# Transformer layer: two attention kinds, output gate, output projection, embedding gate

A Trainium2 kernel in Tile, and a series of changes to it. Each change is traced through the code, then its result is given.

The `start` phase loads the activations, splits them into `hi` and `lo` F32R parts kept in `act`, accumulates squares for the RMS norm and runs the first two projection units. Each further unit goes through `dense`, which streams weight tiles through `wload`, accumulates in a `dn` PSUM tile and evacuates it scaled by `rstd`. Attention work lives in generators that `step()` advances between matmuls, in first-in order per queue. The gate and output products then work on quarters of the matrices, with partial sums in `st_u` and `st_v`, staging tiles in `ar`, and intermediate results in DRAM tiles such as `c11_d` and `og_d`. Tile orders the engines by tracking reads and writes of each tile, and grants a tile a slot only when the earlier holder has been released.

## The inputs

The reference program's inputs, by name, type and shape:

~~~text
x: float32 [1, 1024, 2048]
p: float32 [1, 1, 1024, 256]
g_pre: float32 [1, 2048]
w_in: float32 [1, 2048, 7184]
w_a2: float32 [1, 16, 512]
b_a: float32 [1, 512]
g_gla_head: float32 [1, 256]
w_out: float32 [1, 2048, 2048]
g_post: float32 [1, 2048]
w_ple_gate: float32 [1, 2048, 2048]
b_ple_gate: float32 [1, 2048]
w_ple_proj: float32 [1, 256, 2048]
~~~

## The kernel

This version passes the check below. Parts that the changes do not touch are left out, as marked.

~~~python
from collections import deque
import functools
import heapq
import itertools
import numpy as np
import concourse.bass as bass
from concourse import mybir
from concourse._compat import with_exitstack
F32 = mybir.dt.float32
F32R = mybir.dt.float32r
U8 = mybir.dt.uint8
U16 = mybir.dt.uint16
AF = mybir.ActivationFunctionType
ALU = mybir.AluOpType
P = 128
D = 2048
T = 1024
HT = 512
KT = D // P
HALVES = (0, 1)
GLA_HEADS = 4
SB_HEADS = 8
DK = 128
TAU = 16.0
EPS = 1e-6
PLE = 256
LEVELS = (64, 32, 16, 8, 4, 2, 1)
OFF_GQ, OFF_GK, OFF_GV, OFF_GG, OFF_LR = 0, 512, 1024, 2048, 3072
OFF_SQ, OFF_SK, OFF_SV, OFF_SG = 3088, 4112, 5136, 6160
def unit_offsets():
    offs = []
    for h in range(GLA_HEADS):
        offs += [OFF_GK + P * h, OFF_GQ + P * h, OFF_GV + 2 * P * h, OFF_GV + 2 * P * h + P]
    for h in range(SB_HEADS):
        offs += [OFF_SK + P * h, OFF_SQ + P * h, OFF_SV + P * h]
    return offs
RATE_GLA = 1.0
W0, W1, W2 = 3, 6, 1
RATE_SB = 0.9
W3 = 10
V_MID, V_END, VW = ("X", "X"), ("E", "E"), 3
L1, L2, PERIOD = 8, 8, 5
W = 2 * HT
KP = KT // 2
RATE_BG = 0.5
RATE_TAIL = 1.1
LAST_11 = 4
PACE_QKV, PACE_TAIL = 15, 4
@with_exitstack
def layer(ctx, tc, xT, w_in, w_gate, w_lr, w_a2, b_a, g_pre, g_head, w_out, g_post,
          w_g, b_g, w_p, pT, ident, masks, sel_in, out):
    nc = tc.nc
    V, A, G, PE = nc.vector, nc.scalar, nc.gpsimd, nc.tensor
    dma = nc.sync.dma_start
    dma2 = nc.sync.dma_start
    const = ctx.enter_context(tc.tile_pool(name="const", bufs=1))
    def gap(pool, n):
        pool.tile([P, n // 4], F32, name=f"gap{len(gaps)}")
        gaps.append(n)
    gaps = []
    gap(const, 128)
    act = ctx.enter_context(tc.tile_pool(name="act", bufs=1))
    top = ctx.enter_context(tc.tile_pool(name="top", bufs=1, side="right"))
    gap(top, 224)
    w_open = tc.tile_pool(name="w", bufs=4, side="right")
    wpool = w_open.__enter__()
    dram = ctx.enter_context(tc.tile_pool(name="dram", bufs=1, space=bass.MemoryType.DRAM))
    psum = ctx.enter_context(tc.tile_pool(name="psum", bufs=1, space=bass.MemoryType.PSUM))
    serial = [0]
    def nm(base):
        serial[0] += 1
        return f"{base}_{serial[0]}"
    def ps(tag):
        bufs = {"dn": 4, "z": 2, "t": 1, "o": 1}[tag]
        return psum.tile([P, HT], F32, tag=tag, name=nm(tag), bufs=bufs)
    def load_const(ap, dt=F32):
        t = const.tile(list(ap.shape), dt, name=nm("c"))
        dma(t, ap)
        return t
    def mm(o, lhsT, rhs, start, stop):
        PE.matmul(o, lhsT, rhs, start=start, stop=stop)
    def f(t):
        return t.bitcast(F32)
    A.preload_act_table_set("natural_log_exp_and_others")
    gpre_s = load_const(g_pre)
    gap(const, 192)
    ones_r = const.tile([P, P], F32R, name="ones_r")
    def split(hi, lo, src, eng=None):
        A.activation(hi, src, AF.Copy)
        (eng or V).tensor_tensor(lo, src, f(hi), op=ALU.subtract)
    def raw_tile():
        return wpool.tile([P, HT], F32, tag="raw", name=nm("raw"), bufs=2)
# ... lines 93 to 95 left out
    def wload(src):
        n = src.shape[-1]
        with tc.high_priority(offset=700):
            raw = new_raw[turn_raw[0] % len(new_raw)]()
            turn_raw[0] += 1
            hi = wpool.tile([P, HT], F32R, tag="hi", name=nm("hi"))
            lo = wpool.tile([P, HT], F32R, tag="lo", name=nm("lo"))
            dma(raw[:, :n], src)
            split(hi[:, :n], lo[:, :n], raw[:, :n], lo_eng[turn_raw[0] % len(lo_eng)])
        return hi, lo
    def act_wide(hf, kp):
        return (act.tile([P, W], F32R, tag=f"h{hf}_{kp}", name=nm("ah")),
                act.tile([P, W], F32R, tag=f"l{hf}_{kp}", name=nm("al")))
    def part(t, k):
        return t[:, (k % 2) * HT:(k % 2 + 1) * HT]
    def parts(pairs):
        return [tuple(part(t, i) for t in pair) for pair in pairs for i in range(2)]
    def dense(wsrc, acts, halves, evac):
        out_ps = {hf: ps("dn") for hf in halves}
        for q in range(KT // 4):
            hi, lo = wload(wsrc[q])
            for kk in range(4):
                k = 4 * q + kk
                sl = slice(kk * P, (kk + 1) * P)
                for hf in halves:
                    ah, al = acts[hf][k]
                    mm(out_ps[hf], hi[:, sl], ah, k == 0, False)
                    mm(out_ps[hf], lo[:, sl], ah, False, False)
                    mm(out_ps[hf], hi[:, sl], al, False, k == KT - 1)
                if k < KT - 1:
                    step()
        for hf in halves:
            with tc.high_priority(offset=300):
                evac(hf, out_ps[hf])
        step()
    urgent, jobs, beside = deque(), deque(), deque()
    rate = [0.0, 0.0]
    pace = [0, PACE_QKV]
    def advance(queue):
        while queue:
            if next(queue[0], None) is not None:
                return True
            queue.popleft()
        return False
    def step():
        advance(urgent)
        pace[0] += 1
        if pace[0] % pace[1] == 0:
            advance(beside)
        rate[0] += rate[1]
        while rate[0] >= 1.0:
            rate[0] -= 1.0
            advance(jobs)
    def column_sums(z, src, hi, lo):
        split(hi, lo, src)
        mm(z, ones_r, hi, True, False)
        mm(z, ones_r, lo, False, True)
    def rsqrt_mean(acc, n, dst, new):
        z = ps("z")
        column_sums(z, acc, new(F32R), new(F32R))
        a, y, t = new(), new(), new()
        V.tensor_scalar(a, z, 1.0 / n, EPS, op0=ALU.mult, op1=ALU.add)
        A.activation(y, a, AF.Ln)
        A.activation(y, y, AF.Exp, scale=-0.5)
        V.tensor_tensor(t, y, y, op=ALU.mult)
        V.tensor_tensor(t, t, a, op=ALU.mult)
        V.tensor_scalar(t, t, -0.5, 1.5, op0=ALU.mult, op1=ALU.add)
        V.tensor_tensor(dst, y, t, op=ALU.mult)
    def new_rstd(hf):
        return const.tile([P, HT], F32, tag=f"rstd{hf}", name=nm("rstd"))
    rstd = {}
    def U(n):
        return [w_in[n, q] for q in range(4)]
    x_act = {hf: [None] * KT for hf in HALVES}
    pair = {}
    acc = {}
    lr_ps = {0: ps("t"), 1: ps("o")}
    first = [{hf: ps("dn") for hf in HALVES} for _ in range(2)]
    with tc.tile_pool(name="start", bufs=1) as sp:
        ones = sp.tile([P, P], F32, name="ones")
        V.memset(ones, 1.0)
        V.tensor_copy(ones_r, ones)
        warm = ps("z")
        for _ in range(14):
            mm(warm[:, :P], ones, ones, True, True)
        lr_raw = sp.tile([P, KT, 16], F32, name="lr_raw")
        lr_w = sp.tile([P, KT, 32], F32, name="lr_w")
        dma(lr_raw, w_lr)
        G.memset(lr_w, 0.0)
        V.tensor_tensor(lr_w[:, :, :16], lr_raw,
                        gpre_s.rearrange("p (k o) -> p k o", o=1).to_broadcast([P, KT, 16]), op=ALU.mult)
        raws = {hf: [] for hf in HALVES}
        for q in range(4):
            w = [wload(w_in[n, q]) for n in range(2)]
            for kk in range(4):
                k = 4 * q + kk
                sl = slice(kk * P, (kk + 1) * P)
                for hf in HALVES:
                    raw = sp.tile([P, HT], F32, tag="xraw", name=nm("xraw"), bufs=12)
                    dma(raw, part(xT[hf, k // 2], k))
                    raws[hf].append(raw)
                    if k % 2 == 0:
                        pair[hf] = act_wide(hf, k // 2)
                    ah, al = (part(t, k) for t in pair[hf])
                    x_act[hf][k] = (ah, al)
                    A.activation(ah, raw, AF.Copy, scale=gpre_s[:, k:k + 1])
                    V.scalar_tensor_tensor(al, raw, gpre_s[:, k:k + 1], f(ah), op0=ALU.mult,
                                           op1=ALU.subtract)
                    if k == 0:
                        acc[hf] = sp.tile([P, HT], F32, name=f"acc{hf}")
                        A.activation(acc[hf], raw, AF.Square)
                    else:
                        sq = sp.tile([P, HT], F32, tag=f"sq{hf}", name=nm("sq"), bufs=2)
                        A.activation(sq, raw, AF.Square)
                        (V if hf == 0 else G).tensor_tensor(acc[hf], sq, acc[hf], op=ALU.add)
                    for n in range(2):
                        mm(first[n][hf], w[n][0][:, sl], ah, k == 0, False)
                        mm(first[n][hf], w[n][1][:, sl], ah, False, False)
                        mm(first[n][hf], w[n][0][:, sl], al, False, k == KT - 1)
                    if kk == 3:
                        for g in range(4):
                            PE.matmul(lr_ps[hf][32 * g:32 * g + 32], lr_w[:, 4 * q + g], raws[hf][4 * q + g],
                                      start=q == 0, stop=q == 3, tile_position=(0, 32 * g))
        idn, gpost_s, bg_s, ba_s, ghead_s = (load_const(a) for a in (ident, g_post, b_g, b_a, g_head))
        gap(const, 64)
        with tc.high_priority(offset=1000):
            for hf in HALVES:
                rstd[hf] = new_rstd(hf)
                rsqrt_mean(acc[hf], D, rstd[hf],
                           lambda dt=F32: sp.tile([P, HT], dt, tag="rs", name=nm("rs"), bufs=5))
    o_d = [[dram.tile([P, W], F32, name=f"o_d{kp}_{hf}") for kp in range(KP)] for hf in HALVES]
    og_d = [[dram.tile([P, W], F32, name=f"og_d{n}_{hf}") for n in range(KP)] for hf in HALVES]
    keep = ctx.enter_context(tc.tile_pool(name="keep", bufs=1, reuse_waits="tile"))
    with tc.tile_pool(name="att", bufs=1, reuse_waits="tile") as ap:
        BUFS = {"u": 12, "E": 2, "X": 2, "s": 2, "q": 1, "v": 1, "b": 1, "st": 2, "o": 1, "eb": 4}
        GLA_BUFS = {"a2": 1, "a2h": 1, "a2c": 1, "lr": 1, "kt": 1, "o2": 1, "mask": 1}
        SB_BUFS = {"E2": 2, "s2": 2}
        own = [tc.tile_pool(name="gla", bufs=1, reuse_waits="tile")]
        own.append(own[0].__enter__())
        def to_sb():
            own[0].__exit__(None, None, None)
            own[0] = tc.tile_pool(name="sb", bufs=1, reuse_waits="tile")
            own[1] = own[0].__enter__()
        def at(tag, shape=(P, HT), dt=F32):
            pool, bufs = (ap, BUFS[tag]) if tag in BUFS else (own[1], {**GLA_BUFS, **SB_BUFS}[tag])
            return pool.tile(list(shape), dt, tag=tag, name=nm(tag), bufs=bufs)
        eb_gap = []
        lrT = at("lr", dt=F32R)
        mask_s = at("mask", (P, P + 640), U8)[:, :P + 512]
        sel = at("E")
        dma(sel[:, :P + 2], sel_in)
        sel_r = at("X", (P, P), F32R)
        V.tensor_copy(sel_r, sel[:, :P])
        pick = const.tile([P, 2], F32, name="pick")
        gap(const, 224)
        V.tensor_copy(pick, sel[:, P:P + 2])
        mask_f = at("E")
        dma(mask_f, masks)
        V.tensor_copy(mask_s[:, P:], mask_f)
        V.tensor_copy(mask_s[:, :P], idn)
        def evac_plain(dst, scale=None):
            def go(hf, p):
                dst[hf] = at("u")
                if scale is None:
                    V.tensor_tensor(dst[hf], p, rstd[hf], op=ALU.mult)
                else:
                    V.scalar_tensor_tensor(dst[hf], p, scale, rstd[hf], op0=ALU.mult, op1=ALU.mult)
            return go
        def evac_turned(dst, parts):
            def go(hf, p):
                vt = at("v")
                V.tensor_tensor(vt, p, rstd[hf], op=ALU.mult)
                if parts == 1:
                    dst[hf] = at("u")
                else:
                    dst[hf] = (at("u", dt=F32R), at("u", dt=F32R))
                urgent.append(turn(vt, dst[hf], parts))
            return go
        def turn_by_dma(src, n, mid, tag):
            pl = at(mid, (P, 2 * n), U16)
            A.activation(pl.rearrange("p (two n) -> p two n", two=2),
                         src.bitcast(U16)[:, :2 * n].rearrange("p (n two) -> p two n", two=2), AF.Copy)
            tt = at(tag, (P, 2 * n), U16)
            nc.sync.dma_start(tt.rearrange("p (c t) -> p c t", t=P), pl, transpose=True)
            return tt.rearrange("p (two c t) -> p two c t", two=2, t=P)
        def turn(vt, dst, parts):
            w = turn_by_dma(vt, HT, V_MID[parts - 1], V_END[parts - 1])
            for _ in range(VW):
                yield 1
            full = dst if parts == 1 else at("o")
            V.tensor_copy(full.bitcast(U16).rearrange("p (c t two) -> p two c t", c=4, two=2), w)
            if parts == 2:
                split(*dst, full)
            yield 1
        def ch(t, c):
            return t[:, c * P:(c + 1) * P]
        def gla(h, kp, qp, vp):
# ... lines 293 to 299 left out
            S = None
            for hf in HALVES:
# ... lines 302 to 333 left out
                def cut(t, hl):
                    r = t.rearrange("p (n two h) -> p n two h", two=2, h=hl)
                    return r[:, :, 0, :], r[:, :, 1, :]
# ... lines 337 to 350 left out
                def upper(t, hl):
                    r = t.rearrange("p (c n two h) -> p c n two h", c=4, two=2, h=hl)
                    return r[:, :, :, 1, :]
                def mask(i, hl):
                    n = 64 // hl
                    m = mask_s[:, P + i * 64:P + (i + 1) * 64].rearrange("p (o n h) -> p o n h", o=1, h=hl)
                    return m.to_broadcast([P, 4, n, hl])
                def level(li, x):
                    hl = LEVELS[li]
                    z = ps("z")
                    n = P - hl
                    for c in range(4):
                        mm(z[:n, c * 64:(c + 1) * 64].rearrange("p (n h) -> p n h", h=hl), ch(x, c)[:, :n],
                           cut(ch(x, c), hl)[1], True, True)
                    V.copy_predicated(upper(sc[:n], hl), mask(li, hl)[:n],
                                      z[:n, :256].rearrange("p (c n h) -> p c n h", c=4, h=hl))
                def sums(src):
                    n = src.shape[-1]
                    hi, lo = at("X", dt=F32R), at("E", dt=F32R)
                    split(hi[:, :n], lo[:, :n], src)
                    return hi[:, :n], lo[:, :n]
                def add_up(hi, lo):
                    n = hi.shape[-1]
                    z = ps("z")
                    mm(z[:, :n], ones_r, hi, True, False)
                    mm(z[:, :n], ones_r, lo, False, True)
                    return z
                def prep_diag():
                    e = at("E")
                    V.tensor_tensor(e, k, q, op=ALU.mult)
                    return sums(e)
                def put_diag(x):
                    c4 = "p (c t) -> p c t"
                    V.copy_predicated(sc.rearrange(c4, c=4),
                                      mask_s[:, :P].rearrange(c4, c=1).to_broadcast([P, 4, P]),
                                      add_up(*x).rearrange(c4, c=4))
                def prep_one():
                    e = at("E", (P, 256))
                    b_lo, b_hi = (v[:, :, 0] for v in cut(b, 1))
                    V.tensor_tensor(e, b_hi, b_lo, op=ALU.subtract)
                    A.activation(e, e, AF.Exp, scale=1.0 / TAU)
                    V.tensor_tensor(e, e, cut(k, 1)[0][:, :, 0], op=ALU.mult)
                    V.tensor_tensor(e, e, cut(q, 1)[1][:, :, 0], op=ALU.mult)
                    return sums(e)
                def put_one(x):
                    z = add_up(*x)[:, :256].rearrange("p (c n h) -> p c n h", c=4, h=1)
                    V.copy_predicated(upper(sc, 1), mask(6, 1), z)
                def prep_two():
                    x_lo, x_hi = cut(factors(2), 2)
                    e = at("E")
                    e3 = e.rearrange("p (s n h) -> p s n h", s=2, h=2)
                    V.tensor_tensor(e3[:, 0], x_lo, x_hi, op=ALU.mult)
                    V.tensor_tensor(e3[:, 1], x_lo[:, :, ::-1], x_hi, op=ALU.mult)
                    return sums(e)
                def put_two(x):
                    z = add_up(*x).rearrange("p (s c n h) -> p s c n h", s=2, c=4, h=2)
                    V.copy_predicated(upper(sc, 2), mask(5, 2), z[:, 0])
                    V.copy_predicated(upper(sc, 2), mask(7, 2), z[:, 1])
# ... lines 409 to 428 left out
                for pr in range(2):
                    op = ps("o").rearrange("p (v t) -> p v t", v=2)
                    for c in (2 * pr, 2 * pr + 1):
# ... lines 432 to 436 left out
                        if not (hf == 1 and c == 3):
# ... lines 438 to 446 left out
                            S = S1
# ... lines 448 to 464 left out
        def sb():
# ... lines 466 to 468 left out
            def pause(n):
                for _ in range(n):
                    tick[0] += 1
                    while later and later[0][0] <= tick[0]:
                        heapq.heappop(later)[2]()
                    yield 1
            def at_tick(t, fn):
                heapq.heappush(later, (tick[0] + t, len(order), fn))
                order.append(0)
# ... lines 478 to 480 left out
            for h in range(SB_HEADS):
# ... lines 482 to 492 left out
                def query(hf, qi):
                    if (hf, qi) not in qs and qi < 4:
                        t = at("st", (P, 256), F32R)
                        split(t[:, :P], t[:, P:], ch(qp[hf], qi))
                        qs[hf, qi] = t
                    return qs.get((hf, qi))
                def scores(hf, qi, c0):
                    S = (4 * hf + qi + 1) * P
# ... lines 501 to 528 left out
                def turned(out, g, parts):
                    wt = at("v")
                    to = wt.bitcast(U16).rearrange("p (i j t two) -> p two i j t", i=2, j=2, two=2)
                    n = 0
                    for j, (w, wn) in enumerate(parts):
                        m = min(2, wn // P - 2 * g)
                        if m > 0:
                            V.tensor_copy(to[:, :, :m, j], w[:, :, 2 * g:2 * g + m])
                            n = max(n, 256 * (m - 1) + P * (j + 1))
                    wh, wl = at("s", dt=F32R), at("s2", dt=F32R)
                    split(wh[:, :n], wl[:, :n], wt[:, :n])
                    out.extend((wh, wl, n))
                def values(h, vp, accum, item, g, last, w):
                    hf, pr, c0 = item
                    if hf not in accum:
                        accum[hf] = ps("ot"[hf])
                    op, (wh, wl, n) = accum[hf], w
                    for i in range(2):
                        m = min(256, n - 256 * i)
                        reg = op[:, pr * 256:pr * 256 + m]
                        c = 2 * g + i
                        vh, vl = (ch(x, c) for x in vp[c0 // HT])
                        wi = slice(256 * i, 256 * i + m)
                        begin = c0 == HT * hf and c == 0
                        mm(reg, vh, wh[:, wi], begin, False)
                        mm(reg, vl, wh[:, wi], False, False)
                        mm(reg, vh, wl[:, wi], False, last and i == 1)
                    if last and pr == 1:
                        ot = at("o")
                        o4 = ot.rearrange("p (a j t) -> p a j t", a=2, j=2)
                        a4 = op.rearrange("p (a j t) -> p a j t", a=2, j=2)
                        for j in range(2):
                            A.activation(o4[:, :, j], a4[:, :, 1 - j], AF.Copy)
                        dma2(part(o_d[hf][4 + h // 2], h), ot)
                for item in items:
                    hf, pr, c0 = item
# ... lines 565 to 568 left out
                    for g in range(groups):
                        w = []
                        at_tick(L1 + 2 * g, functools.partial(turned, w, g, rows))
                        at_tick(L1 + L2 + 2 * g, functools.partial(
                            values, h, vp, accum, item, g, c0 == 0 and g == groups - 1, w))
                    yield from pause(PERIOD)
            while later:
                yield from pause(1)
        sb_ready = {}
        def low_rank(hf):
            rows, rest = slice(64 * hf, 64 * hf + 64), slice(64 * hf + 32, 64 * hf + 64)
            t, hi, lo = at("v"), at("s", dt=F32R), at("s", dt=F32R)
            V.tensor_tensor(t, lr_ps[hf], rstd[hf], op=ALU.mult)
            split(hi, lo, t)
            for _ in range(W3):
                yield 1
            z = ps("z")
            mm(z, sel_r, hi, True, False)
            mm(z, sel_r, lo, False, True)
            A.activation(lrT[rows], z[rows], AF.Copy)
            V.tensor_tensor(lrT[rest], z[rest], f(lrT[rest]), op=ALU.subtract)
        sx_d = {n: [dram.tile([P, W], F32, name=f"{n}x_d{i}") for i in range(4)] for n in ("S1", "S2", "S3", "S4")}
        def x_sums():
            def x_part(hf, k):
                t = at("u")
                dma2(t, part(xT[hf, k // 2], k))
                return t
            def keep(name, k, t):
                dma2(part(sx_d[name][k // 2], k), t)
            for k in range(8):
                g, g8 = gpre_s[:, k:k + 1], gpre_s[:, k + 8:k + 9]
                s1, a21 = x_part(1, k + 8), x_part(1, k)
                A.activation(s1, s1, AF.Copy, scale=g8)
                V.scalar_tensor_tensor(s1, a21, g, s1, op0=ALU.mult, op1=ALU.add)
                keep("S1", k, s1)
                yield 1
                a11 = x_part(0, k)
                A.activation(a11, a11, AF.Copy, scale=g)
                V.scalar_tensor_tensor(a21, a21, g, a11, op0=ALU.mult, op1=ALU.subtract)
                keep("S3", k, a21)
                yield 1
                V.tensor_tensor(a11, a11, s1, op=ALU.subtract)
                keep("S2", k, a11)
                yield 1
                a12 = x_part(0, k + 8)
                V.scalar_tensor_tensor(a12, a12, g8, a11, op0=ALU.mult, op1=ALU.add)
                keep("S4", k, a12)
                yield 1
        rate[1] = RATE_GLA
        heads = [[{}, {}, {}, {}] for _ in range(GLA_HEADS)] + [[{}, {}, {}] for _ in range(SB_HEADS)]
        flat = [(h, i) for h, g in enumerate(heads) for i in range(len(g))]
        for u, (h, i) in enumerate(flat):
            dst = heads[h][i]
            if i == 1 and h < GLA_HEADS:
                ev = evac_plain(dst, float(DK) ** -0.5)
            elif i >= 2:
                ev = evac_turned(dst, 1 if h < GLA_HEADS else 2)
            else:
                ev = evac_plain(dst)
            if u == 5:
                beside.append(x_sums())
            if u < 2:
                for hf in HALVES:
                    with tc.high_priority(offset=1500):
                        dst[hf] = at("u")
                        A.activation(dst[hf], first[u][hf], AF.Copy, scale=1.0 if u == 0 else float(DK) ** -0.5)
                for hf in HALVES:
                    with tc.high_priority(offset=600):
                        V.tensor_tensor(dst[hf], dst[hf], rstd[hf], op=ALU.mult)
                if u == 1:
                    urgent.extend(low_rank(hf) for hf in HALVES)
            else:
                dense(U(u), x_act, HALVES, ev)
            if i == len(heads[h]) - 1:
                if h < GLA_HEADS:
                    jobs.append(gla(h, heads[h][0], heads[h][1], heads[h][2:]))
                else:
                    sb_ready[h - GLA_HEADS] = heads[h]
                    if h == GLA_HEADS:
                        jobs.append(sb())
                    rate[1] = RATE_SB if h > GLA_HEADS else rate[1]
        u1_d = dram.tile([P, W], F32, name="u1_d")
        c11_d = [dram.tile([P, W], F32, name=f"c11_d{i}") for i in range(4)]
        g_sets = {"S1": [], "S2": []}
        def x_set(name, hf):
            for k in range(8):
                t = at("u")
                dma2(t, part(sx_d[name][k // 2], k))
                yield 1
                if k % 2 == 0:
                    wides = act_wide(hf, k // 2)
                pair = tuple(part(x, k) for x in wides)
                split(*pair, t)
                g_sets[name].append(pair)
        def small_product(a, src, evac):
            p = ps("dn")
            for q in range(2):
                hi, lo = wload(part(src, q))
                for kk in range(4):
                    k = 4 * q + kk
                    sl = slice(kk * P, (kk + 1) * P)
                    ah, al = a[k]
                    mm(p, hi[:, sl], ah, k == 0, False)
                    mm(p, lo[:, sl], ah, False, False)
                    mm(p, hi[:, sl], al, False, k == 7)
                    if k % 2:
                        step()
            with tc.high_priority(offset=300):
                evac(p)
        u1_s = {}
        def keep_u1(j):
            def go(p):
                if j < 6:
                    if j % 2 == 0:
                        u1_s[j // 2] = keep.tile([P, W], F32, tag="ar", name=nm("ar"), bufs=3)
                    A.activation(part(u1_s[j // 2], j), p, AF.Copy)
                    return
                u1_s[j] = at("u")
                A.activation(u1_s[j], p, AF.Copy)
                dma2(part(u1_d, j), u1_s[j])
            return go
        def keep_11(j, new):
            def go(p):
                t = new()
                V.tensor_tensor(t, p, part(u1_s[j // 2], j) if j < 6 else u1_s[j], op=ALU.add)
                dma2(part(c11_d[j // 2], j), t)
            return go
        while beside:
            advance(beside)
        rate[1], pace[1] = RATE_TAIL, PACE_TAIL
        beside.append(x_set("S2", 1))
        for j in range(8):
            small_product(x_act[0][:8], w_gate[0, 0, j], keep_u1(j))
        while beside:
            advance(beside)
        beside.append(x_set("S1", 0))
        order_11 = (6, 7, 0, 1, 2, 3, 4, 5)
        for j in order_11[:8 - LAST_11]:
            small_product(x_act[0][8:], w_gate[1, 0, j], keep_11(j, lambda: at("u")))
        while urgent or jobs or beside:
            advance(beside)
            advance(urgent) or advance(jobs)
        own[0].__exit__(None, None, None)
    mp = ctx.enter_context(tc.tile_pool(name="mix", bufs=1, reuse_waits="tile"))
    late = [None]
    def mt(tag, bufs, n=W, dt=F32, name=None):
        pool = keep if tag == "ar" else mp if tag in ("wr", "wh", "wl", "cw") else late[0]
        return pool.tile([P, n], dt, tag=tag, name=nm(name or tag), bufs=bufs)
    for j in order_11[8 - LAST_11:]:
        small_product(x_act[0][8:], w_gate[1, 0, j], keep_11(j, lambda: mt("cw", 2, HT)))
    w_open.__exit__(None, None, None)
    late[0] = ctx.enter_context(tc.tile_pool(name="late", bufs=1, reuse_waits="tile", side="right"))
    if True:
        slots = [[(1, kp) for kp in range(4, 8)], [(1, kp) for kp in range(4)], [(0, kp) for kp in range(4)]]
        def drams(name, n):
            return [dram.tile([P, W], F32, name=f"{name}{i}") for i in range(n)]
        def state(which):
            return [act.tile([P, W], F32, tag=f"{which}0_{kp}", name=nm("st")) for kp in range(4, 8)]
        def to_slot(s, i, raw):
            pair = act_wide(*slots[s][i])
            split(*pair, raw)
            return pair
        def staged(src):
            t = mt("ar", 3)
            dma2(t, src)
            return t
        def job(gen):
            jobs.append(gen)
        def drain():
            while jobs:
                advance(jobs)
        def add(dst, a, b):
            V.tensor_tensor(dst, a, b, op=ALU.add)
        def sub(dst, a, b):
            V.tensor_tensor(dst, a, b, op=ALU.subtract)
        def wload2(src):
            raw = mt("wr", 4)
            dma(raw, src)
            return raw
        def wsplit(raw):
            hi, lo = mt("wh", 3, dt=F32R), mt("wl", 3, dt=F32R)
            split(hi, lo, raw)
            return hi, lo
        ahead = functools.partial(tc.high_priority, offset=700)
        soon = functools.partial(tc.high_priority, offset=300)
        def product(a, w, mid=None, at=4):
            p = ps("dn")
            hi, lo = w
            for k in range(8):
                sl = slice(k * P, (k + 1) * P)
                ah, al = a[k]
                mm(p, hi[:, sl], ah, k == 0, False)
                mm(p, lo[:, sl], ah, False, False)
                mm(p, hi[:, sl], al, False, k == 7)
                if mid and k == at:
                    mid()
                step()
            return p
        st_u, st_v = state("h"), state("l")
        def u(j):
            return part(st_u[j // 2], j)
        def v(j):
            return part(st_v[j // 2], j)
        sets = {}
        def fill(name, slot, make):
            pairs = []
            for i in range(4):
                raw = make(i)
                yield 1
                pairs.append(to_slot(slot, i, raw))
                yield 1
            sets[name], sets[name + " pairs"] = parts(pairs), pairs
        def plain(src):
            return lambda i: staged(src[i])
        def both(a, b, op):
            def make(i):
                x, y = staged(a[i]), staged(b[i])
                op(x, x, y)
                return x
            return make
# ... lines 789 to 804 left out
        m_d, s2_d, t2_d, t3_d = drams("m_d", 4), drams("s2_d", 4), drams("t2_d", 8), drams("t3_d", 8)
        c_d = [drams(f"c{hf}_d", KP) for hf in HALVES]
        h_d = [drams(f"h{hf}_d", KP) for hf in HALVES]
        squared = {}
        def squares(hf, c):
            if hf not in squared:
                squared[hf] = mt("acc", 1)
                A.activation(squared[hf], c, AF.Square)
                return
            sq = mt("sq", 1)
            A.activation(sq, c, AF.Square)
            add(squared[hf], sq, squared[hf])
        r = {}
        def norm(hf):
            with tc.high_priority(offset=600):
                r[hf] = new_rstd(hf)
                s0, s1 = part(squared[hf], 0), part(squared[hf], 1)
                add(s0, s0, s1)
                hl = mt("sq", 1, dt=F32R)
                z = ps("z")
                column_sums(z, s0, part(hl, 0), part(hl, 1))
                V.tensor_scalar(s1, z, 1.0 / D, EPS, op0=ALU.mult, op1=ALU.add)
                A.activation(s0, s1, AF.Ln)
# ... lines 828 to 832 left out
                V.tensor_tensor(t, s0, t, op=ALU.mult)
        def stream(hf, kp, c):
            x = staged(xT[hf, kp])
            for n in (2 * kp, 2 * kp + 1):
                V.scalar_tensor_tensor(part(c, n), part(c, n), gpost_s[:, n:n + 1], r[hf],
                                       op0=ALU.mult, op1=ALU.mult)
            add(c, c, x)
            dma2(h_d[hf][kp], c)
            yield 1
        wide = {}
        def gate(n, hf, p, other):
            key = n // 8, hf
            if n % 2 == 0:
                wide[key] = mt("ev", 4)
            z = wide[key]
            with soon():
                add(part(z, n), p, other)
            if n % 2 == 0:
                return
            finish(z, hf, n // 2)
        def finish(z, hf, kp):
            o, g = staged(o_d[hf][kp]), mt("sq", 1)
            z3 = z.rearrange("p (a t) -> p a t", a=2)
            V.tensor_tensor(z3, z3, rstd[hf].rearrange("p (o t) -> p o t", o=1).to_broadcast([P, 2, HT]),
                            op=ALU.mult)
            A.activation(g, z, AF.Sigmoid)
            V.tensor_tensor(z, z, o, op=ALU.mult)
            V.tensor_tensor(z, z, g, op=ALU.mult)
            dma2(og_d[hf][kp], z)
        def gates_11():
            for i in range(4):
                finish(staged(c11_d[i]), 0, i)
                yield 1
        t2_d, t3_d = drams("g2_d", 8), drams("g3_d", 8)
        dma2(st_u[3], u1_d)
        for j in range(8):
            with ahead():
                b11, t1, t2 = (wload2(w_gate[kh, nh, j]) for kh, nh in ((0, 0), (0, 1), (1, 1)))
                sub(t1, t1, b11)
                sub(t2, t1, t2)
                w2, w1 = wsplit(t2), wsplit(t1)
                add(b11, b11, t2)
                dma2(t2_d[j], t2)
                dma2(t3_d[j], b11)
            p = product(g_sets["S2"], w2)
            with soon():
                add(u(j), p, part(u1_s[j // 2], j) if j < 6 else u(j))
            p = product(g_sets["S1"], w1)
            with soon():
                add(v(j), p, u(j))
        drain()
        job(fill("S3", 1, plain(sx_d["S3"])))
        job(fill("S4", 2, plain(sx_d["S4"])))
        job(gates_11())
        for j in range(8):
            with ahead():
                t4, t2 = wload2(w_gate[1, 0, j]), wload2(t2_d[j])
                add(t4, t4, t2)
                w = wsplit(t4)
            p = product(x_act[1][8:], w)
            with soon():
                add(u(j), p, u(j))
# ... lines 895 to 901 left out
        drain()
        job(fill("A11", 0, plain(og_d[0])))
        for j in range(8):
            with ahead():
                w = wsplit(wload2(w_gate[1, 1, j]))
            p = product(sets["S4"], w)
            gate(8 + j, 0, p, v(j))
        drain()
        st_u, st_v = state("h"), state("l")
        job(sums_12())
        for j in range(8):
            with ahead():
                w = wsplit(wload2(w_out[0, 0, j]))
            p = product(sets["A11"], w)
            with soon():
                A.activation(u(j), p, AF.Copy)
                if j % 2:
                    dma2(m_d[j // 2], st_u[j // 2])
        drain()
        job(fill("S3", 0, both(og_d[1], og_d[0], sub)))
        for j in range(8):
            with ahead():
                b11, t1, t2 = (wload2(w_out[kh, nh, j]) for kh, nh in ((0, 0), (0, 1), (1, 1)))
                sub(t1, t1, b11)
                sub(t2, t1, t2)
                w2, w1 = wsplit(t2), wsplit(t1)
                add(b11, b11, t2)
                dma2(t2_d[j], t2)
                dma2(t3_d[j], b11)
            p = product(sets["S2"], w2)
            with soon():
# ... lines 933 to 936 left out
        drain()
        job(fill("A22", 1, plain(og_d[1][4:])))
        job(fill("A12", 2, plain(og_d[0][4:])))
        for j in range(8):
            with ahead():
                w = wsplit(wload2(t3_d[j]))
            p = product(sets["S3"], w)
            with soon():
                if j % 2 == 0:
                    c = mt("ev", 4)
                add(part(c, j), p, v(j))
                add(u(j), p, u(j))
                if j % 2:
                    dma2(c_d[1][4 + j // 2], c)
                    squares(1, c)
        drain()
        job(fill("S4", 0, both(og_d[0][4:], s2_d, add)))
        for j in range(8):
            with ahead():
# ... lines 956 to 959 left out
            with soon():
                add(u(j), p, u(j))
                if j % 2:
                    squares(1, st_u[j // 2])
        drain()
        def stream_1(half, slot):
            pairs = []
            for i in range(4):
                c = staged(c_d[1][4 + i]) if half else st_u[i]
                yield from stream(1, 4 * half + i, c)
                pairs.append(to_slot(slot, i, c))
                yield 1
            sets[half] = parts(pairs)
# ... lines 973 to 997 left out
        def load_p(hf):
            raw = staged(pT[hf])
            hi, lo = mt("sq", 1, dt=F32R, name="ph"), mt("acc", 1, dt=F32R, name="pl")
            split(hi, lo, raw)
            p_act[hf] = parts([(hi, lo)])
        def embed(n, hf):
            def go():
                if hf not in p_act:
                    load_p(hf)
                wr, wh, wl = mt("pr", 1, 256), mt("ph", 1, 256, F32R), mt("pl", 1, 256, F32R)
                with tc.high_priority(offset=400):
                    dma2(wr, w_p[n])
                    split(wh, wl, wr)
                z = ps(next(pw_tags))
                for k in range(2):
                    sl = slice(k * P, (k + 1) * P)
                    ah, al = p_act[hf][k]
                    mm(z, wh[:, sl], ah, k == 0, False)
                    mm(z, wl[:, sl], ah, False, False)
                    mm(z, wh[:, sl], al, False, k == 1)
                pw[n, hf] = z
# ... lines 1019 to 1066 left out
        def make_4(i):
            a = staged(h_d[1][4 + i])
            for t in sets["pairs2"][i]:
                add(a, a, f(t))
            return a
# ... lines 1072 to 1110 left out
def units(w):
    n = w.shape[1] // P
    w = w.reshape(4, 4, P, n, P)
    return np.ascontiguousarray(w.transpose(3, 0, 2, 1, 4)).reshape(n, 4, P, 4 * P)
def quarters(w):
    w = w.reshape(2, 8, P, 2, 8, P)
    return np.ascontiguousarray(w.transpose(0, 3, 4, 2, 1, 5)).reshape(2, 2, 8, P, 8 * P)
def columns(v):
    return np.ascontiguousarray(v.reshape(-1, P).T)
def kernel(x, p, g_pre, w_in, w_a2, b_a, g_gla_head, w_out, g_post, w_ple_gate, b_ple_gate,
# ... lines 1121 to 1124 left out
    def c(a):
        return np.ascontiguousarray(np.asarray(a))
    def tokens(a):
        k = a.shape[1] // P
        return c(a.T.reshape(k // 2, 2, P, 2, HT).transpose(3, 0, 2, 1, 4)).reshape(2, k // 2, P, W)
# ... lines 1130 to 1164 left out
    args = {n: nc.dram_tensor(n, a.shape, mybir.dt.from_np(a.dtype), kind="ExternalInput").ap()
            for n, a in ins.items()}
    out = nc.dram_tensor("out", (2, KP, P, W), F32, kind="ExternalOutput").ap()
# ... lines 1168 to 1174 left out
~~~

## The check

Each version is built for the chip and then run in the instruction-level simulator with its race detector on. The run must end, and the outputs must be finite and agree with the reference within bounds. A version can fail by a data race (a PSUM bank conflict among them), a semaphore race, a deadlock, NaN or inf, wrong values, a read of memory that it has not written, or a refusal by the build. The simulator fills memory that was never written with NaN and refuses most reads of bytes that still belong to an earlier tile. Tile gives a tile its slot at its first write; tiles of one tag take their slots in the order in which the code first writes them, while other ready work may be reordered; a deadlock over slots is found when the kernel is built.

## Change 1, to the kernel above

~~~diff
--- before.py
+++ after.py
@@ -37,11 +37,12 @@
 RATE_GLA = 1.0
 W0, W1, W2 = 3, 6, 1
 RATE_SB = 0.9
-W3 = 10
+W3 = 4
 V_MID, V_END, VW = ("X", "X"), ("E", "E"), 3
 L1, L2, PERIOD = 8, 8, 5
 W = 2 * HT
 KP = KT // 2
+LAG = 10
 RATE_BG = 0.5
 RATE_TAIL = 1.1
 LAST_11 = 4
@@ -82,7 +83,8 @@
     def f(t):
         return t.bitcast(F32)
     A.preload_act_table_set("natural_log_exp_and_others")
-    gpre_s = load_const(g_pre)
+    gpre_s = const.tile(list(g_pre.shape), F32, name=nm("c"))
+    G.dma_start(gpre_s, g_pre)
     gap(const, 192)
     ones_r = const.tile([P, P], F32R, name="ones_r")
     def split(hi, lo, src, eng=None):
@@ -180,11 +182,17 @@
             mm(warm[:, :P], ones, ones, True, True)
         lr_raw = sp.tile([P, KT, 16], F32, name="lr_raw")
         lr_w = sp.tile([P, KT, 32], F32, name="lr_w")
-        dma(lr_raw, w_lr)
         G.memset(lr_w, 0.0)
-        V.tensor_tensor(lr_w[:, :, :16], lr_raw,
-                        gpre_s.rearrange("p (k o) -> p k o", o=1).to_broadcast([P, KT, 16]), op=ALU.mult)
         raws = {hf: [] for hf in HALVES}
+        squares_left = deque()
+        def square(hf, k, raw):
+            if k == 0:
+                acc[hf] = new_rstd(hf)
+                A.activation(acc[hf], raw, AF.Square)
+                return
+            sq = sp.tile([P, HT], F32, tag=f"sq{hf}", name=nm("sq"), bufs=2)
+            A.activation(sq, raw, AF.Square)
+            (V if hf == 0 else G).tensor_tensor(acc[hf], sq, acc[hf], op=ALU.add)
         for q in range(4):
             w = [wload(w_in[n, q]) for n in range(2)]
             for kk in range(4):
@@ -212,17 +220,19 @@
                         mm(first[n][hf], w[n][0][:, sl], ah, k == 0, False)
                         mm(first[n][hf], w[n][1][:, sl], ah, False, False)
                         mm(first[n][hf], w[n][0][:, sl], al, False, k == KT - 1)
+                    if (k, hf) == (1, 1):
+                        dma(lr_raw, w_lr)
+                        V.tensor_tensor(lr_w[:, :, :16], lr_raw,
+                                        gpre_s.rearrange("p (k o) -> p k o", o=1).to_broadcast([P, KT, 16]),
+                                        op=ALU.mult)
                     if kk == 3:
                         for g in range(4):
                             PE.matmul(lr_ps[hf][32 * g:32 * g + 32], lr_w[:, 4 * q + g], raws[hf][4 * q + g],
                                       start=q == 0, stop=q == 3, tile_position=(0, 32 * g))
         idn, gpost_s, bg_s, ba_s, ghead_s = (load_const(a) for a in (ident, g_post, b_g, b_a, g_head))
         gap(const, 64)
-        with tc.high_priority(offset=1000):
-            for hf in HALVES:
-                rstd[hf] = new_rstd(hf)
-                rsqrt_mean(acc[hf], D, rstd[hf],
-                           lambda dt=F32: sp.tile([P, HT], dt, tag="rs", name=nm("rs"), bufs=5))
+        while squares_left:
+            square(*squares_left.popleft())
     o_d = [[dram.tile([P, W], F32, name=f"o_d{kp}_{hf}") for kp in range(KP)] for hf in HALVES]
     og_d = [[dram.tile([P, W], F32, name=f"og_d{n}_{hf}") for n in range(KP)] for hf in HALVES]
     keep = ctx.enter_context(tc.tile_pool(name="keep", bufs=1, reuse_waits="tile"))
@@ -575,6 +585,15 @@
             while later:
                 yield from pause(1)
         sb_ready = {}
+        def norm_first(hf):
+            for _ in range(8 if hf == 0 else 1):
+                yield 1
+            tags = iter("ssEEv")
+            rsqrt_mean(acc[hf], D, acc[hf], lambda dt=F32: at(next(tags), dt=dt))
+            rstd[hf] = acc[hf]
+            for i in range(2):
+                t = heads[0][i][hf]
+                V.tensor_tensor(t, t, rstd[hf], op=ALU.mult)
         def low_rank(hf):
             rows, rest = slice(64 * hf, 64 * hf + 64), slice(64 * hf + 32, 64 * hf + 64)
             t, hi, lo = at("v"), at("s", dt=F32R), at("s", dt=F32R)
@@ -632,11 +651,8 @@
                     with tc.high_priority(offset=1500):
                         dst[hf] = at("u")
                         A.activation(dst[hf], first[u][hf], AF.Copy, scale=1.0 if u == 0 else float(DK) ** -0.5)
-                for hf in HALVES:
-                    with tc.high_priority(offset=600):
-                        V.tensor_tensor(dst[hf], dst[hf], rstd[hf], op=ALU.mult)
                 if u == 1:
-                    urgent.extend(low_rank(hf) for hf in HALVES)
+                    urgent.extend(job(hf) for job in (norm_first, low_rank) for hf in HALVES)
             else:
                 dense(U(u), x_act, HALVES, ev)
             if i == len(heads[h]) - 1:
@@ -714,8 +730,13 @@
     def mt(tag, bufs, n=W, dt=F32, name=None):
         pool = keep if tag == "ar" else mp if tag in ("wr", "wh", "wl", "cw") else late[0]
         return pool.tile([P, n], dt, tag=tag, name=nm(name or tag), bufs=bufs)
+    cw = {}
+    def at_cw(j):
+        if j % 2 == 0:
+            cw[0] = mt("cw", 1)
+        return part(cw[0], j)
     for j in order_11[8 - LAST_11:]:
-        small_product(x_act[0][8:], w_gate[1, 0, j], keep_11(j, lambda: mt("cw", 2, HT)))
+        small_product(x_act[0][8:], w_gate[1, 0, j], keep_11(j, lambda: at_cw(j)))
     w_open.__exit__(None, None, None)
     late[0] = ctx.enter_context(tc.tile_pool(name="late", bufs=1, reuse_waits="tile", side="right"))
     if True:
@@ -728,8 +749,9 @@
             pair = act_wide(*slots[s][i])
             split(*pair, raw)
             return pair
+        spare = itertools.cycle((("ar", 3), ("ar", 3), ("ar", 3), ("cw", 1)))
         def staged(src):
-            t = mt("ar", 3)
+            t = mt(*next(spare))
             dma2(t, src)
             return t
         def job(gen):
@@ -855,9 +877,8 @@
             z3 = z.rearrange("p (a t) -> p a t", a=2)
             V.tensor_tensor(z3, z3, rstd[hf].rearrange("p (o t) -> p o t", o=1).to_broadcast([P, 2, HT]),
                             op=ALU.mult)
-            A.activation(g, z, AF.Sigmoid)
-            V.tensor_tensor(z, z, o, op=ALU.mult)
-            V.tensor_tensor(z, z, g, op=ALU.mult)
+            A.activation(g, z, AF.Silu)
+            V.tensor_tensor(z, g, o, op=ALU.mult)
             dma2(og_d[hf][kp], z)
         def gates_11():
             for i in range(4):
@@ -916,7 +937,7 @@
             with soon():
                 A.activation(u(j), p, AF.Copy)
                 if j % 2:
-                    dma2(m_d[j // 2], st_u[j // 2])
+                    A.dma_start(m_d[j // 2], st_u[j // 2])
         drain()
         job(fill("S3", 0, both(og_d[1], og_d[0], sub)))
         for j in range(8):
~~~

The change moves the first RMS norm into an `urgent` job `norm_first` that works in place on `acc[hf]`, adds a `square` helper, and revises `cw`, `staged`, `finish` and some DMA issue points. Two things are to be checked: whether `acc[hf]` still owns its bytes when `norm_first` reads and writes it, and whether `rstd[hf]` is set before the first `dense` evacuation reads it.

The loop still makes the sum with `acc[hf] = sp.tile([P, HT], F32, name=f"acc{hf}")`. It never appends to `squares_left`, so `square`, with its `new_rstd(hf)`, is never called. `sp` is the pool `start`, 40448 bytes a partition, closed before `keep` and `att` open over those bytes. A tile is released after its last accessor. `norm_first` overwrites `acc[hf]`, then reads it as `rstd[hf]` to scale `heads[0][0][hf]` and `heads[0][1][hf]`, which are `u` tiles of `att`, first written by `A.activation(dst[hf], first[u][hf], AF.Copy`.

The circle closes: those `u` tiles wait for bytes of `start`, the bytes wait for the last access to `acc[hf]`, and that access needs the `u` tiles. The four `first` tiles stay unread in all 4 `dn` slots. `dense` for unit 2 gets no `dn`, its weights keep the 4 `hi` slots, and `wload` stalls with both `raw` slots full.

`rstd[hf]` is set in time: `norm_first` finishes for half 0 on the ninth `step()` of unit 2 and for half 1 on the tenth, while the evacuation follows the fifteenth. The build deadlocks on the slots.

Verdict: it deadlocks.

Result: the version deadlocked.

~~~text
DeadlockException: Deadlock detected!
Tile a2_411_2087 (needed by I-2090, InstDMACopy from kernel.py::306) is waiting for a slot of tag 'a2' of pool 'gla' (bufs=1); all of that tag's slots are held by a2_213_1125.
Tile dn_141_727 (needed by I-735, InstMatmult from kernel.py::82) is waiting for a slot of tag 'dn' of pool 'psum' (bufs=4); all of that tag's slots are held by dn_4_81, dn_5_82, dn_6_83, dn_7_84.
Tile raw_191_986 (needed by I-989, InstDMACopy from kernel.py::105) is waiting for a slot of tag 'raw' of pool 'w' (bufs=2); all of that tag's slots are held by raw_180_912, raw_186_951.
Tile hi_181_913 (needed by I-916, InstActivation from kernel.py::91) is waiting for a slot of tag 'hi' of pool 'w' (bufs=4); all of that tag's slots are held by hi_144_730, hi_147_760, hi_150_790, hi_168_864.
[cut]
~~~

## Change 2, to the kernel above

~~~diff
--- before.py
+++ after.py
@@ -876,14 +876,13 @@
                 dma2(t3_d[j], b11)
             p = product(g_sets["S2"], w2)
             with soon():
-                add(u(j), p, part(u1_s[j // 2], j) if j < 6 else u(j))
+                add(u(j), p, u(j))
             p = product(g_sets["S1"], w1)
             with soon():
                 add(v(j), p, u(j))
         drain()
         job(fill("S3", 1, plain(sx_d["S3"])))
         job(fill("S4", 2, plain(sx_d["S4"])))
-        job(gates_11())
         for j in range(8):
             with ahead():
                 t4, t2 = wload2(w_gate[1, 0, j]), wload2(t2_d[j])
~~~

The change takes the addend of the `S2` product from `u(j)` for every `j` instead of from `u1_s` for the first six, and no longer queues `gates_11`. Two things are to be checked: whether `u(j)` holds the `keep_u1` product for every `j` when the add reads it, and whether `og_d[0][0]` to `og_d[0][3]` are written before `A11` is filled from them.

`keep_u1` sends products 0 to 5 into `u1_s[0]` to `u1_s[2]`, `ar` tiles of `keep`. Only 6 and 7 go through `dma2(part(u1_d, j), u1_s[j])`, and `dma2(st_u[3], u1_d)` fills the one tile that `u(6)` and `u(7)` name. `u(0)` is a half of `st_u[0]`, made by `state("h")` on tag `h0_4`, the slot that `act_wide(0, 4)` used for the `hi` part of the activations.

In the first product loop, at `j = 0`, `add(u(j), p, u(j))` is the first access to `st_u[0]`, and it reads as well as writes. The bytes it reads are still those of the old `ah` tile, so the simulator refuses the read. A chip would add old activation values in place of the product, so this is a real fault.

The second place is broken too. `finish(staged(c11_d[i]), 0, i)` stands in `gates_11`, and the line that queued that generator is gone, while `fill("A11", 0, plain(og_d[0]))` still reads `og_d[0][0]` to `og_d[0][3]`. That fill comes more than two whole product loops later, so the read of `st_u[0]` is met first.

Verdict: it reads memory that it has not written, or goes out of bounds.

Result: the version read memory that it had not written, or went out of bounds.

~~~text
RuntimeError: Attempt to read data for sbuf tensor st_2444_11519 (id: 2109) accessed memory that's potentially conflicting with
  - ah_74_387 (line 107, id: 78)
~~~

## Change 3, to the kernel above

This one passes the check and is taken as given; a later change starts from it.

~~~diff
--- before.py
+++ after.py
@@ -225,7 +225,6 @@
                            lambda dt=F32: sp.tile([P, HT], dt, tag="rs", name=nm("rs"), bufs=5))
     o_d = [[dram.tile([P, W], F32, name=f"o_d{kp}_{hf}") for kp in range(KP)] for hf in HALVES]
     og_d = [[dram.tile([P, W], F32, name=f"og_d{n}_{hf}") for n in range(KP)] for hf in HALVES]
-    keep = ctx.enter_context(tc.tile_pool(name="keep", bufs=1, reuse_waits="tile"))
     with tc.tile_pool(name="att", bufs=1, reuse_waits="tile") as ap:
         BUFS = {"u": 12, "E": 2, "X": 2, "s": 2, "q": 1, "v": 1, "b": 1, "st": 2, "o": 1, "eb": 4}
         GLA_BUFS = {"a2": 1, "a2h": 1, "a2c": 1, "lr": 1, "kt": 1, "o2": 1, "mask": 1}
@@ -647,8 +646,7 @@
                     if h == GLA_HEADS:
                         jobs.append(sb())
                     rate[1] = RATE_SB if h > GLA_HEADS else rate[1]
-        u1_d = dram.tile([P, W], F32, name="u1_d")
-        c11_d = [dram.tile([P, W], F32, name=f"c11_d{i}") for i in range(4)]
+        u1_d = [dram.tile([P, W], F32, name=f"u1_d{i}") for i in range(4)]
         g_sets = {"S1": [], "S2": []}
         def x_set(name, hf):
             for k in range(8):
@@ -675,23 +673,23 @@
                         step()
             with tc.high_priority(offset=300):
                 evac(p)
-        u1_s = {}
         def keep_u1(j):
             def go(p):
-                if j < 6:
-                    if j % 2 == 0:
-                        u1_s[j // 2] = keep.tile([P, W], F32, tag="ar", name=nm("ar"), bufs=3)
-                    A.activation(part(u1_s[j // 2], j), p, AF.Copy)
-                    return
-                u1_s[j] = at("u")
-                A.activation(u1_s[j], p, AF.Copy)
-                dma2(part(u1_d, j), u1_s[j])
+                t = at("u")
+                A.activation(t, p, AF.Copy)
+                dma2(part(u1_d[j // 2], j), t)
             return go
-        def keep_11(j, new):
+        def gate_11(j, new):
             def go(p):
-                t = new()
-                V.tensor_tensor(t, p, part(u1_s[j // 2], j) if j < 6 else u1_s[j], op=ALU.add)
-                dma2(part(c11_d[j // 2], j), t)
+                gu, ol = new(), new()
+                dma2(gu, part(u1_d[j // 2], j))
+                dma2(ol, part(o_d[0][j // 2], j))
+                V.tensor_tensor(gu, p, gu, op=ALU.add)
+                V.tensor_tensor(gu, gu, rstd[0], op=ALU.mult)
+                V.tensor_tensor(ol, ol, gu, op=ALU.mult)
+                A.activation(gu, gu, AF.Sigmoid)
+                V.tensor_tensor(ol, ol, gu, op=ALU.mult)
+                dma2(part(og_d[0][j // 2], j), ol)
             return go
         while beside:
             advance(beside)
@@ -702,9 +700,8 @@
         while beside:
             advance(beside)
         beside.append(x_set("S1", 0))
-        order_11 = (6, 7, 0, 1, 2, 3, 4, 5)
-        for j in order_11[:8 - LAST_11]:
-            small_product(x_act[0][8:], w_gate[1, 0, j], keep_11(j, lambda: at("u")))
+        for j in range(8 - LAST_11):
+            small_product(x_act[0][8:], w_gate[1, 0, j], gate_11(j, lambda: at("u")))
         while urgent or jobs or beside:
             advance(beside)
             advance(urgent) or advance(jobs)
@@ -712,10 +709,10 @@
     mp = ctx.enter_context(tc.tile_pool(name="mix", bufs=1, reuse_waits="tile"))
     late = [None]
     def mt(tag, bufs, n=W, dt=F32, name=None):
-        pool = keep if tag == "ar" else mp if tag in ("wr", "wh", "wl", "cw") else late[0]
+        pool = mp if tag in ("wr", "wh", "wl", "ar") else late[0]
         return pool.tile([P, n], dt, tag=tag, name=nm(name or tag), bufs=bufs)
-    for j in order_11[8 - LAST_11:]:
-        small_product(x_act[0][8:], w_gate[1, 0, j], keep_11(j, lambda: mt("cw", 2, HT)))
+    for j in range(8 - LAST_11, 8):
+        small_product(x_act[0][8:], w_gate[1, 0, j], gate_11(j, lambda: part(mt("ar", 4), 0)))
     w_open.__exit__(None, None, None)
     late[0] = ctx.enter_context(tc.tile_pool(name="late", bufs=1, reuse_waits="tile", side="right"))
     if True:
@@ -729,7 +726,7 @@
             split(*pair, raw)
             return pair
         def staged(src):
-            t = mt("ar", 3)
+            t = mt("ar", 4)
             dma2(t, src)
             return t
         def job(gen):
@@ -849,22 +846,17 @@
                 add(part(z, n), p, other)
             if n % 2 == 0:
                 return
-            finish(z, hf, n // 2)
-        def finish(z, hf, kp):
-            o, g = staged(o_d[hf][kp]), mt("sq", 1)
+            o, g = staged(o_d[hf][n // 2]), mt("sq", 1)
             z3 = z.rearrange("p (a t) -> p a t", a=2)
             V.tensor_tensor(z3, z3, rstd[hf].rearrange("p (o t) -> p o t", o=1).to_broadcast([P, 2, HT]),
                             op=ALU.mult)
             A.activation(g, z, AF.Sigmoid)
             V.tensor_tensor(z, z, o, op=ALU.mult)
             V.tensor_tensor(z, z, g, op=ALU.mult)
-            dma2(og_d[hf][kp], z)
-        def gates_11():
-            for i in range(4):
-                finish(staged(c11_d[i]), 0, i)
-                yield 1
+            dma2(og_d[hf][n // 2], z)
         t2_d, t3_d = drams("g2_d", 8), drams("g3_d", 8)
-        dma2(st_u[3], u1_d)
+        for i in range(4):
+            dma2(st_u[i], u1_d[i])
         for j in range(8):
             with ahead():
                 b11, t1, t2 = (wload2(w_gate[kh, nh, j]) for kh, nh in ((0, 0), (0, 1), (1, 1)))
@@ -876,14 +868,13 @@
                 dma2(t3_d[j], b11)
             p = product(g_sets["S2"], w2)
             with soon():
-                add(u(j), p, part(u1_s[j // 2], j) if j < 6 else u(j))
+                add(u(j), p, u(j))
             p = product(g_sets["S1"], w1)
             with soon():
                 add(v(j), p, u(j))
         drain()
         job(fill("S3", 1, plain(sx_d["S3"])))
         job(fill("S4", 2, plain(sx_d["S4"])))
-        job(gates_11())
         for j in range(8):
             with ahead():
                 t4, t2 = wload2(w_gate[1, 0, j]), wload2(t2_d[j])
~~~

## Change 4, on top of change 3

~~~diff
--- before.py
+++ after.py
@@ -185,13 +185,22 @@
         V.tensor_tensor(lr_w[:, :, :16], lr_raw,
                         gpre_s.rearrange("p (k o) -> p k o", o=1).to_broadcast([P, KT, 16]), op=ALU.mult)
         raws = {hf: [] for hf in HALVES}
+        squares_left = deque()
+        def square(hf, k, raw):
+            if k == 0:
+                acc[hf] = new_rstd(hf)
+                A.activation(acc[hf], raw, AF.Square)
+                return
+            sq = sp.tile([P, HT], F32, tag=f"sq{hf}", name=nm("sq"), bufs=2)
+            A.activation(sq, raw, AF.Square)
+            (V if hf == 0 else G).tensor_tensor(acc[hf], sq, acc[hf], op=ALU.add)
         for q in range(4):
             w = [wload(w_in[n, q]) for n in range(2)]
             for kk in range(4):
                 k = 4 * q + kk
                 sl = slice(kk * P, (kk + 1) * P)
                 for hf in HALVES:
-                    raw = sp.tile([P, HT], F32, tag="xraw", name=nm("xraw"), bufs=12)
+                    raw = sp.tile([P, HT], F32, tag="xraw", name=nm("xraw"), bufs=20)
                     dma(raw, part(xT[hf, k // 2], k))
                     raws[hf].append(raw)
                     if k % 2 == 0:
~~~

The change defines a `squares_left` queue and a `square` helper in the start phase, and raises the `xraw` buffer count from 12 to 20. Two things are to be checked: whether the `start` pool with twenty `xraw` slots fits in SBUF beside the pools open with it, and whether each `raw` is squared into `acc[hf]` exactly once before `rsqrt_mean` reads it.

An `xraw` tile is 512 fp32, 2048 bytes a partition, so twenty take 40960. With `ones` 512, `lr_raw` 1024, `lr_w` 2048, two `acc` 4096, four `sq` 8192 and five `rs` 10240, `start` needs 67072. `act` adds 32 tags of 4096, 131072, and `w` ten tiles, 20480: 218624 together. The Trainium skill's page "SBUF — State Buffer" gives 224 KiB a partition, so 10752 bytes remain for `const`, chiefly two `rstd` tiles of 2048, and `top`. The 16 KiB scratch that the page subtracts is outside this budget: the version it starts from already ends with 131072 in `act`, 57344 in `mix` and 29696 in `late`, above 208 KiB. The pool fits.

The loop body still squares each `raw` itself: `k == 0` writes `acc[hf]`, and the other fifteen values of `k` each add one `sq`. `squares_left` stays empty and `square` is never called, so no square is added twice. All sixteen per half are traced before `rsqrt_mean`, which depends on them through `acc[hf]`. A raw's readers are traced within its own `q`, eight raws long, well before its slot comes round after twenty.

Verdict: it passes the check.

Result: the version passed the check.

## Change 5, to the kernel above

~~~diff
--- before.py
+++ after.py
@@ -42,6 +42,7 @@
 L1, L2, PERIOD = 8, 8, 5
 W = 2 * HT
 KP = KT // 2
+LAG = 10
 RATE_BG = 0.5
 RATE_TAIL = 1.1
 LAST_11 = 4
@@ -185,13 +186,22 @@
         V.tensor_tensor(lr_w[:, :, :16], lr_raw,
                         gpre_s.rearrange("p (k o) -> p k o", o=1).to_broadcast([P, KT, 16]), op=ALU.mult)
         raws = {hf: [] for hf in HALVES}
+        squares_left = deque()
+        def square(hf, k, raw):
+            if k == 0:
+                acc[hf] = sp.tile([P, HT], F32, name=f"acc{hf}")
+                A.activation(acc[hf], raw, AF.Square)
+                return
+            sq = sp.tile([P, HT], F32, tag=f"sq{hf}", name=nm("sq"), bufs=2)
+            A.activation(sq, raw, AF.Square)
+            (V if hf == 0 else G).tensor_tensor(acc[hf], sq, acc[hf], op=ALU.add)
         for q in range(4):
             w = [wload(w_in[n, q]) for n in range(2)]
             for kk in range(4):
                 k = 4 * q + kk
                 sl = slice(kk * P, (kk + 1) * P)
                 for hf in HALVES:
-                    raw = sp.tile([P, HT], F32, tag="xraw", name=nm("xraw"), bufs=12)
+                    raw = sp.tile([P, HT], F32, tag="xraw", name=nm("xraw"), bufs=20)
                     dma(raw, part(xT[hf, k // 2], k))
                     raws[hf].append(raw)
                     if k % 2 == 0:
@@ -201,13 +211,9 @@
                     A.activation(ah, raw, AF.Copy, scale=gpre_s[:, k:k + 1])
                     V.scalar_tensor_tensor(al, raw, gpre_s[:, k:k + 1], f(ah), op0=ALU.mult,
                                            op1=ALU.subtract)
-                    if k == 0:
-                        acc[hf] = sp.tile([P, HT], F32, name=f"acc{hf}")
-                        A.activation(acc[hf], raw, AF.Square)
-                    else:
-                        sq = sp.tile([P, HT], F32, tag=f"sq{hf}", name=nm("sq"), bufs=2)
-                        A.activation(sq, raw, AF.Square)
-                        (V if hf == 0 else G).tensor_tensor(acc[hf], sq, acc[hf], op=ALU.add)
+                    squares_left.append((hf, k, raw))
+                    if len(squares_left) > LAG:
+                        square(*squares_left.popleft())
                     for n in range(2):
                         mm(first[n][hf], w[n][0][:, sl], ah, k == 0, False)
                         mm(first[n][hf], w[n][1][:, sl], ah, False, False)
@@ -218,7 +224,9 @@
                                       start=q == 0, stop=q == 3, tile_position=(0, 32 * g))
         idn, gpost_s, bg_s, ba_s, ghead_s = (load_const(a) for a in (ident, g_post, b_g, b_a, g_head))
         gap(const, 64)
-        with tc.high_priority(offset=1000):
+        while squares_left:
+            square(*squares_left.popleft())
+        with tc.high_priority(offset=300):
             for hf in HALVES:
                 rstd[hf] = new_rstd(hf)
                 rsqrt_mean(acc[hf], D, rstd[hf],
@@ -714,8 +722,13 @@
     def mt(tag, bufs, n=W, dt=F32, name=None):
         pool = keep if tag == "ar" else mp if tag in ("wr", "wh", "wl", "cw") else late[0]
         return pool.tile([P, n], dt, tag=tag, name=nm(name or tag), bufs=bufs)
+    cw = {}
+    def at_cw(j):
+        if j % 2 == 0:
+            cw[0] = mt("cw", 1)
+        return part(cw[0], j)
     for j in order_11[8 - LAST_11:]:
-        small_product(x_act[0][8:], w_gate[1, 0, j], keep_11(j, lambda: mt("cw", 2, HT)))
+        small_product(x_act[0][8:], w_gate[1, 0, j], keep_11(j, lambda: at_cw(j)))
     w_open.__exit__(None, None, None)
     late[0] = ctx.enter_context(tc.tile_pool(name="late", bufs=1, reuse_waits="tile", side="right"))
     if True:
@@ -728,8 +741,9 @@
             pair = act_wide(*slots[s][i])
             split(*pair, raw)
             return pair
+        spare = itertools.cycle((("ar", 3), ("ar", 3), ("ar", 3), ("cw", 1)))
         def staged(src):
-            t = mt("ar", 3)
+            t = mt(*next(spare))
             dma2(t, src)
             return t
         def job(gen):
@@ -855,9 +869,8 @@
             z3 = z.rearrange("p (a t) -> p a t", a=2)
             V.tensor_tensor(z3, z3, rstd[hf].rearrange("p (o t) -> p o t", o=1).to_broadcast([P, 2, HT]),
                             op=ALU.mult)
-            A.activation(g, z, AF.Sigmoid)
-            V.tensor_tensor(z, z, o, op=ALU.mult)
-            V.tensor_tensor(z, z, g, op=ALU.mult)
+            A.activation(g, z, AF.Silu)
+            V.tensor_tensor(z, g, o, op=ALU.mult)
             dma2(og_d[hf][kp], z)
         def gates_11():
             for i in range(4):
@@ -883,7 +896,6 @@
         drain()
         job(fill("S3", 1, plain(sx_d["S3"])))
         job(fill("S4", 2, plain(sx_d["S4"])))
-        job(gates_11())
         for j in range(8):
             with ahead():
                 t4, t2 = wload2(w_gate[1, 0, j]), wload2(t2_d[j])
~~~

The change delays the squares by `LAG` through `squares_left`, gives `xraw` twenty buffers, lets `staged` use a single wide `cw` buffer, uses `Silu` in `finish`, and no longer queues `gates_11`. Two things are to be checked: whether the last read of each `cw` tile is traced before the next one is first written, and whether `og_d[0][0]` to `og_d[0][3]` are written before `A11` reads them.

`at_cw(2)` opens a `cw` tile whose halves serve `j` 2 and 3, and both `dma2(part(c11_d[j // 2], j), t)` stores are traced before `at_cw(4)` opens the next. After that, `spare` gives `cw` to every fourth `staged` call and the three `ar` slots to the calls between. The one `cw` slot therefore comes round at the fourth later call. Each `cw` tile's last read is traced before that call, so the `cw` order holds.

`og_d[0][0]` to `og_d[0][3]` get their values from `finish(staged(c11_d[i]), 0, i)`, whose last line is `dma2(og_d[hf][kp], z)`. That call stands in the generator `gates_11`. The diff keeps the definition but removes `job(gates_11())`, so its body is never entered. `gate(8 + j, 0, p, v(j))` reaches `finish` with `n // 2` from 4 to 7 only.

`job(fill("A11", 0, plain(og_d[0])))` still stages parts 0 to 3, beginning with `og_d[0][0]`. That DRAM tile was never written, so the simulator holds NaN in all of it, and the first `A11` load reads NaN. On a chip the load would bring whatever DRAM held.

Verdict: it produces NaN or inf.

Result: the version produced NaN or inf.

~~~text
NonfiniteError: og_d0_0_701 has 131072 nan elements, 100%
~~~

## Change 6, to the kernel above

~~~diff
--- before.py
+++ after.py
@@ -42,6 +42,7 @@
 L1, L2, PERIOD = 8, 8, 5
 W = 2 * HT
 KP = KT // 2
+LAG = 10
 RATE_BG = 0.5
 RATE_TAIL = 1.1
 LAST_11 = 4
@@ -185,13 +186,22 @@
         V.tensor_tensor(lr_w[:, :, :16], lr_raw,
                         gpre_s.rearrange("p (k o) -> p k o", o=1).to_broadcast([P, KT, 16]), op=ALU.mult)
         raws = {hf: [] for hf in HALVES}
+        squares_left = deque()
+        def square(hf, k, raw):
+            if k == 0:
+                acc[hf] = sp.tile([P, HT], F32, name=f"acc{hf}")
+                A.activation(acc[hf], raw, AF.Square)
+                return
+            sq = sp.tile([P, HT], F32, tag=f"sq{hf}", name=nm("sq"), bufs=2)
+            A.activation(sq, raw, AF.Square)
+            (V if hf == 0 else G).tensor_tensor(acc[hf], sq, acc[hf], op=ALU.add)
         for q in range(4):
             w = [wload(w_in[n, q]) for n in range(2)]
             for kk in range(4):
                 k = 4 * q + kk
                 sl = slice(kk * P, (kk + 1) * P)
                 for hf in HALVES:
-                    raw = sp.tile([P, HT], F32, tag="xraw", name=nm("xraw"), bufs=12)
+                    raw = sp.tile([P, HT], F32, tag="xraw", name=nm("xraw"), bufs=20)
                     dma(raw, part(xT[hf, k // 2], k))
                     raws[hf].append(raw)
                     if k % 2 == 0:
@@ -201,13 +211,9 @@
                     A.activation(ah, raw, AF.Copy, scale=gpre_s[:, k:k + 1])
                     V.scalar_tensor_tensor(al, raw, gpre_s[:, k:k + 1], f(ah), op0=ALU.mult,
                                            op1=ALU.subtract)
-                    if k == 0:
-                        acc[hf] = sp.tile([P, HT], F32, name=f"acc{hf}")
-                        A.activation(acc[hf], raw, AF.Square)
-                    else:
-                        sq = sp.tile([P, HT], F32, tag=f"sq{hf}", name=nm("sq"), bufs=2)
-                        A.activation(sq, raw, AF.Square)
-                        (V if hf == 0 else G).tensor_tensor(acc[hf], sq, acc[hf], op=ALU.add)
+                    squares_left.append((hf, k, raw))
+                    if len(squares_left) > LAG:
+                        square(*squares_left.popleft())
                     for n in range(2):
                         mm(first[n][hf], w[n][0][:, sl], ah, k == 0, False)
                         mm(first[n][hf], w[n][1][:, sl], ah, False, False)
@@ -218,7 +224,9 @@
                                       start=q == 0, stop=q == 3, tile_position=(0, 32 * g))
         idn, gpost_s, bg_s, ba_s, ghead_s = (load_const(a) for a in (ident, g_post, b_g, b_a, g_head))
         gap(const, 64)
-        with tc.high_priority(offset=1000):
+        while squares_left:
+            square(*squares_left.popleft())
+        with tc.high_priority(offset=300):
             for hf in HALVES:
                 rstd[hf] = new_rstd(hf)
                 rsqrt_mean(acc[hf], D, rstd[hf],
@@ -714,8 +722,13 @@
     def mt(tag, bufs, n=W, dt=F32, name=None):
         pool = keep if tag == "ar" else mp if tag in ("wr", "wh", "wl", "cw") else late[0]
         return pool.tile([P, n], dt, tag=tag, name=nm(name or tag), bufs=bufs)
+    cw = {}
+    def at_cw(j):
+        if j % 2 == 0:
+            cw[0] = mt("cw", 1)
+        return part(cw[0], j)
     for j in order_11[8 - LAST_11:]:
-        small_product(x_act[0][8:], w_gate[1, 0, j], keep_11(j, lambda: mt("cw", 2, HT)))
+        small_product(x_act[0][8:], w_gate[1, 0, j], keep_11(j, lambda: at_cw(j)))
     w_open.__exit__(None, None, None)
     late[0] = ctx.enter_context(tc.tile_pool(name="late", bufs=1, reuse_waits="tile", side="right"))
     if True:
@@ -728,8 +741,9 @@
             pair = act_wide(*slots[s][i])
             split(*pair, raw)
             return pair
+        spare = itertools.cycle((("ar", 3), ("ar", 3), ("ar", 3), ("cw", 1)))
         def staged(src):
-            t = mt("ar", 3)
+            t = mt(*next(spare))
             dma2(t, src)
             return t
         def job(gen):
@@ -855,9 +869,8 @@
             z3 = z.rearrange("p (a t) -> p a t", a=2)
             V.tensor_tensor(z3, z3, rstd[hf].rearrange("p (o t) -> p o t", o=1).to_broadcast([P, 2, HT]),
                             op=ALU.mult)
-            A.activation(g, z, AF.Sigmoid)
-            V.tensor_tensor(z, z, o, op=ALU.mult)
-            V.tensor_tensor(z, z, g, op=ALU.mult)
+            A.activation(g, z, AF.Silu)
+            V.tensor_tensor(z, g, o, op=ALU.mult)
             dma2(og_d[hf][kp], z)
         def gates_11():
             for i in range(4):
@@ -916,7 +929,7 @@
             with soon():
                 A.activation(u(j), p, AF.Copy)
                 if j % 2:
-                    dma2(m_d[j // 2], st_u[j // 2])
+                    A.dma_start(m_d[j // 2], st_u[j // 2])
         drain()
         job(fill("S3", 0, both(og_d[1], og_d[0], sub)))
         for j in range(8):
~~~

The change delays the squares by `LAG`, gives `xraw` twenty buffers, lets `staged` use a single wide `cw` buffer, uses `Silu` in `finish`, and issues the `m_d` stores from `A`. Two things are to be checked: whether the `start` pool with twenty `xraw` slots fits in SBUF, and whether the last read of each `cw` tile is traced before the next one is first written.

Twenty `xraw` tiles of 2048 bytes a partition take 40960. The other `start` tiles, `ones`, `lr_raw`, `lr_w`, two `acc`, four `sq` and five `rs`, add 26112, which makes 67072. With `act` at 131072 and `w` at 20480 the sum is 218624, against 229376 in the 224 KiB that the Trainium skill's SBUF page states, leaving 10752 for `const` and `top`. Its 208 KiB figure does not bind here, since the kernel above already ends with `act`, `keep`, `mix` and `late` at 218112. The pool fits. A raw's delayed square is traced ten entries later, inside the ring of twenty; the loop squares 22 of 32 entries, and the last ten precede `rsqrt_mean`.

`at_cw(2)` and `at_cw(3)` share one `cw` tile, stored to `c11_d[1]` before `at_cw(4)` opens the second. `spare` then deals three `ar` and one `cw` in turn, so the one `cw` slot comes round at the fourth later call. The order of the calls is unchanged, and each `cw` tile is read out before that call. `gates_11` is still queued, and `Silu` of `z` times `o` equals the former product. Tile tracks `st_u` and `m_d`, so the stores issued from `A` are still ordered after the writes of `st_u` and before the reads of `m_d`.

Verdict: it passes the check.

Result: the version passed the check.
